# A change to a kernel

A Trainium2 kernel in raw Bass. Each change is traced through the code before it is run; then its result is given, and at the end why.

## The inputs

From the reference program:

~~~python
D_MODEL = 1024
BATCH = 1
SEQ = 1024
DEPTH = 1
GLA_HEADS = 4
GLA_DK = 64
GLA_DV = 128
GLA_RANK = 16
GLA_TAU = 16.0
GLA_CHUNK = 64
SGU_GROUPS = 4
SGU_DC = 128
SGU_CHUNK = 128
D_FF = 4 * D_MODEL
EPS = 1e-6
GLA_QK = GLA_HEADS * GLA_DK
GLA_V = GLA_HEADS * GLA_DV
SGU_W = SGU_GROUPS * SGU_DC
D_MIX = GLA_V + SGU_W
IN_SIZES = (GLA_QK, GLA_QK, GLA_V, GLA_V, GLA_RANK, GLA_RANK, SGU_W, SGU_W)
D_IN = GLA_QK * 2 + GLA_V * 2 + GLA_RANK * 2 + SGU_W * 2
SPLIT_POINTS = (GLA_QK, 2 * GLA_QK, 2 * GLA_QK + GLA_V, 2 * GLA_QK + 2 * GLA_V,
                2 * GLA_QK + 2 * GLA_V + GLA_RANK, 2 * GLA_QK + 2 * GLA_V + 2 * GLA_RANK,
                2 * GLA_QK + 2 * GLA_V + 2 * GLA_RANK + SGU_W)
_first_inputs = first_inputs
_narrow_inputs = first_inputs
D_MIX_2 = 2 * D_MODEL
D_SSM = D_MIX_2 // 2
SSM_HEAD_DIM = 64
SSM_HEADS = D_SSM // SSM_HEAD_DIM
SSM_GROUPS = 2
SSM_HEADS_PER_GROUP = SSM_HEADS // SSM_GROUPS
D_STATE = 128
D_CONV = 5
CHUNK = 128
def setup_inputs(seed=0):
    out = dict(first_inputs(seed))
    for name, value in second_inputs(seed + 1).items():
        if name != "x":
            out[name + "_2"] = value
    for name, value in third_inputs(seed + 2).items():
        if name != "x":
            out[name + "_3"] = value
    return out
def setup_inputs(seed=0):
    import zlib
    import numpy as np
    out = dict(_drawn_inputs(seed))
    spreads = {}
    factors = {}
    for name, (base, spread) in spreads.items():
        noise = np.random.default_rng([zlib.crc32(name.encode()), seed]).standard_normal(out[name].shape)
        drawn = base * np.exp(spread * noise) if base else spread * noise
        out[name] = __import__('jax').numpy.asarray(drawn.astype(out[name].dtype))
    for name, factor in factors.items():
        out[name] = (out[name] * factor).astype(out[name].dtype)
    return out
~~~

## The kernel

This version passes the check below. Parts that the changes do not touch are left out, as marked.

~~~python
import math
from contextlib import ExitStack
from itertools import chain, islice
import numpy as np
import concourse.bass as bass
from concourse import mybir
F32 = mybir.dt.float32
F32R = mybir.dt.float32r
I32 = mybir.dt.int32
ALU = mybir.AluOpType
ACT = mybir.ActivationFunctionType
AX = mybir.AxisListType
ADD, SUB, MUL, MAX, MIN = ALU.add, ALU.subtract, ALU.mult, ALU.max, ALU.min
ALPHA = 2.0 ** 0.25
S = 1024
NT = 8
class Table:
    def __init__(self, sems):
        self.sems, self.at, self.frees = sems, {}, {}
# ... lines 20 to 23 left out
    def inc(self, sem, *event, free=None):
        n = self.n[sem] = self.n.get(sem, 0) + 1
        self.at[event] = (self.sems[sem], n)
        if free is not None:
            self.freed_by.setdefault(free, []).append((self.sems[sem], n))
        return self.sems[sem], 1
    def now(self, sem, *event):
        self.at[event] = (self.sems[sem], self.n.get(sem, 0))
    def last(self, sem):
        return self.sems[sem], self.n.get(sem, 0)
# ... lines 34 to 39 left out
    def also(self, sem, free):
        self.freed_by.setdefault(free, []).append(self.last(sem))
# ... lines 42 to 46 left out
        self.at[event] = (self.sems[sem], n)
# ... lines 48 to 53 left out
        self.tiles, self.place, self.prev = tiles, {}, {}
# ... lines 55 to 57 left out
    def take(self, key, hold=False):
        for _ in self.tiles:
            self.i = (self.i + 1) % len(self.tiles)
            if self.i not in self.held:
                break
        else:
            raise RuntimeError("no buffer is free")
        if hold:
            self.held.add(self.i)
        return self.put(self.i, key)
    def put(self, i, key):
        self.place[key], self.prev[key], self.cur[i] = i, self.cur[i], key
        return self.tiles[i]
    def drop(self, *key):
        self.held.discard(self.place[key])
    def of(self, *key):
        return self.tiles[self.place.get(key, 0)]
# ... lines 75 to 82 left out
    def __init__(self, i, at, queue=None):
        self.i, self.at, self.queue, self.seen = i, at, queue, {}
    def wait_ge(self, sem, n):
        if n > self.seen.get(id(sem), 0):
            self.i.wait_ge(sem, n)
            self.seen[id(sem)] = n
    def take(self, ring, *key, hold=False):
        t = ring.take(key, hold)
        self.vacant(ring, *key)
        return t
# ... lines 93 to 95 left out
    def dma(self, out, in_, *event, free=None):
        sem = self.at.next_dma(self.queue)
        self.wait_ge(*self.at.last(sem))
        self.i.dma_start(out, in_).then_inc(*self.at.landed(sem, *event, free=free))
# ... lines 100 to 106 left out
        self.activation, self.copy, self.mul = i.activation, i.copy, i.mul
# ... lines 108 to 118 left out
        self.tensor_tensor, self.memset, self.affine_select, self.iota = (i.tensor_tensor, i.memset,
                                                                          i.affine_select, i.iota)
# ... lines 121 to 123 left out
def weave(*parts):
    live = [[g, n, 0] for g, n in parts]
    while live:
        x = min(live, key=lambda x: (x[2] + 0.5) / x[1])
        x[2] += 1
        try:
            next(x[0])
        except StopIteration:
            live.remove(x)
def steps(g):
    for _ in g:
        pass
# ... lines 136 to 143 left out
def mms(e, out, pairs, first=True, last=True):
    n, ins = len(pairs), None
    for j, (l, r) in enumerate(pairs):
        ins = e.matmul(out, l, r, start=(first and j == 0), stop=(last and j == n - 1), skip_group_check=True)
    return ins
def half(th):
    return slice(th * 512, th * 512 + 512)
# ... lines 151 to 155 left out
def program(nc, A, out, ctx):
    names = [0]
    def sbt(c, shape, dt=F32):
        names[0] += 1
        return c.enter_context(nc.sbuf_tensor(f"t{names[0]}", shape, dt))
# ... lines 161 to 163 left out
    ZG = dram("zg_scratch", [1024, S], F32, kind="Internal").ap()
# ... lines 165 to 169 left out
    at = Table({k: ctx.enter_context(nc.semaphore(n)) for k, n in sems.items()})
# ... lines 171 to 177 left out
    ident = sbt(ctx, [128, 128])
# ... lines 179 to 184 left out
    PD = Ring([ctx.enter_context(nc.psum_tensor(f"pd{i}", [128, 512], F32)) for i in range(4)])
    PQt = [ctx.enter_context(nc.psum_tensor(f"pq{i}", [128, 1024], F32)) for i in range(2)]
    PB = Ring([PQt[0][:, 0:512], PQt[0][:, 512:1024], PQt[1][:, 0:512], PQt[1][:, 512:1024]])
    rings = [PD, PB]
    def ring(c, n, shape, dt=F32):
        r = Ring([sbt(c, shape, dt) for _ in range(n)])
        rings.append(r)
        return r
# ... lines 193 to 202 left out
    def pe_unit(e, W, parts, k0=0, k=8):
        i, c = turn("pe"), sum(n for _, n in parts)
        if i == len(units):
            pieces, o = [], 0
            for c0, n in parts:
                src = W[k0 * 128:(k0 + k) * 128, c0:c0 + n].rearrange("(k p) c -> p k c", p=128)
                pieces.append((WR[i % 3][:, 0:k * c].rearrange("p (k c) -> p k c", k=k)[:, :, o:o + n], src))
                o += n
            units.append((k * c, pieces))
        e.wait_ge(*at["wh", i])
        e.wait_ge(*at["wl", i])
        return Unit(i, k, c)
    def pe_done(u):
        at.now("pe", "w_used", u.i)
    def act_unit(e):
        n = turn("act")
        for i in ([0, 1] if n == 0 else [n + 1]):
            if i < len(units):
                e.wait_ge(*at["w_landed", i])
                if i >= 2:
                    e.wait_ge(*at["w_used", i - 2])
                z = units[i][0]
                e.activation(WH[i % 2][:, 0:z], WR[i % 3][:, 0:z], ACT.Copy).then_inc(*at.inc("wh", "wh", i))
    def dve_unit(e):
        n = turn("dve")
        for i in ([0, 1] if n == 0 else [n + 1]):
            if i < len(units):
                z = units[i][0]
                e.wait_ge(*at["w_landed", i])
                e.wait_ge(*at["wh", i])
                e.tensor_tensor(WL[i % 3][:, 0:z], WR[i % 3][:, 0:z], WH[i % 2][:, 0:z].bitcast(F32),
                                SUB).then_inc(*at.inc("wl", "wl", i))
    def sp_unit(e):
        n = turn("sp")
        for i in ([0, 1, 2] if n == 0 else [n + 2]):
            if i < len(units):
                if i >= 3:
                    e.wait_ge(*at["w_used", i - 3])
                for dst, src in units[i][1]:
                    e.i.dma_start(dst, src).then_inc(*at.landed(f"wr{i % 3}", "w_landed", i))
    def fm(e, u, m0, th, v, *key):
        b = e.take(PD, *key)
        for k in range(8):
            e.wait_ge(*at["HTh", v, k, th])
            e.wait_ge(*at["HTl", v, k, th])
            ins = mms(e, b[:, :], three(u.h[:, k, m0:m0 + 128], u.l[:, k, m0:m0 + 128],
                                        HTh[:, k, half(th)], HTl[:, k, half(th)]), first=k == 0, last=k == 7)
        ins.then_inc(*at.inc("pe", *key))
# ... lines 251 to 287 left out
    for i, parts in enumerate(COLS):
# ... lines 289 to 293 left out
    def pc(name, i=0):
        c = col[name] + i
        return PC[:, c:c + 1]
    ph = ExitStack()
# ... lines 298 to 301 left out
    def pool_setup(e):
        e.memset(ident[:, :], 0.0).then_inc(*at.inc("pool", "z"))
        e.wait_ge(*at["z"])
        e.affine_select(out=ident[:, :], in_=ident[:, :], compare_op=ALU.not_equal, fill=1.0,
                        base=0, pattern=[[-1, 128]], channel_multiplier=1).then_inc(*at.inc("pool", "ident"))
# ... lines 307 to 312 left out
        for i, parts in enumerate(COLS):
# ... lines 314 to 321 left out
        for i, parts in enumerate(COLS):
# ... lines 323 to 369 left out
    def dve_rstd(e, v, th):
        sl = slice(16 + th * 4, 20 + th * 4)
        e.wait_ge(*at["ss", v, th * 4 + 3])
        e.tensor_scalar(st[:, sl], ss[:, sl], 1.0 / 1024, 1e-6, MUL, ADD).then_inc(*at.inc("dve", "ms", v, th))
    def pool_rstd(e, v, th):
        sl = slice(16 + th * 4, 20 + th * 4)
# ... lines 376 to 401 left out
        for th in range(2):
# ... lines 403 to 405 left out
        for th in range(2):
            act_squares(e, X, v, th, ready)
        for th in range(2):
# ... lines 409 to 425 left out
        for th in range(2):
# ... lines 427 to 485 left out
        for _ in range(n):
            turns(e)
    x_in = A["x"][0]
    ph = ExitStack()
# ... lines 490 to 492 left out
    ph = ExitStack()
# ... lines 494 to 518 left out
    def pool_gla_setup(e):
# ... lines 520 to 525 left out
        for hf in range(2):
            r = slice(64 * hf, 64 * hf + 64)
            e.affine_select(out=mk[r, 0, :], in_=mk[r, 0, :], compare_op=ALU.is_ge, fill=0.0,
                            base=0, pattern=[[1, 64]], channel_multiplier=-1).then_inc(*at.inc("pool", "mka", hf))
            e.affine_select(out=mk[r, 1, :], in_=mk[r, 1, :], compare_op=ALU.is_gt, fill=0.0,
                            base=0, pattern=[[-1, 64]], channel_multiplier=1).then_inc(*at.inc("pool", "mkb", hf))
# ... lines 532 to 540 left out
        for th in range(2):
# ... lines 542 to 545 left out
        for th in range(2):
# ... lines 547 to 550 left out
        for th in range(2):
# ... lines 552 to 556 left out
        for th in range(2):
# ... lines 558 to 561 left out
        for th in range(2):
# ... lines 563 to 611 left out
        for _, pieces in ahead(n):
# ... lines 613 to 624 left out
        for _, pieces in ahead(n):
# ... lines 626 to 630 left out
        for _, pieces in ahead(n):
# ... lines 632 to 639 left out
    def pe_gla(e, pt, d):
        for th in range(2):
# ... lines 642 to 650 left out
        for th in range(2):
# ... lines 652 to 678 left out
        for hh in range(2):
            r = slice(64 * hh, 64 * hh + 64)
            for th in range(2):
# ... lines 682 to 685 left out
                for j in range(4):
                    tt = th * 4 + j
                    mms(e, b[:, j * 128:(j + 1) * 128], [(Am[:, hh, tt, :], vt[:, tt, hh * 128:(hh + 1) * 128])],
                        last=False)
# ... lines 690 to 697 left out
        for th in range(2):
# ... lines 699 to 711 left out
        e.activation(GE, GE, ACT.Exp, scale=-1.0).then_inc(*at.inc("act", "zexp", pt, d))
        e.wait_ge(*at.last("act"))
        e.activation(GE, GE, ACT.Ln, bias=1.0).then_inc(*at.inc("act", "zln", pt, d))
# ... lines 715 to 720 left out
        e.activation(GE, GD, ACT.Exp, scale=-1.0).then_inc(*at.inc("act", "ek", pt, d))
# ... lines 722 to 729 left out
        for th in range(2):
# ... lines 731 to 733 left out
        for _ in range(10):
# ... lines 735 to 826 left out
        for _ in range(4):
# ... lines 828 to 854 left out
    def idle(n):
        for _ in range(n):
            yield
# ... lines 858 to 889 left out
    ph = ExitStack()
    X1 = sbt(ph, [128, NT, 1024])
    ph2 = ExitStack()
# ... lines 893 to 900 left out
    ph2 = ExitStack()
# ... lines 902 to 1024 left out
        for th in range(2):
# ... lines 1026 to 1041 left out
        for th in range(2):
            act_squares(e, X1, "f1", th, lambda tt: ("xadd", 15, tt, 1))
        for th in range(2):
# ... lines 1045 to 1056 left out
        for th in range(2):
# ... lines 1058 to 1088 left out
        for th in range(2):
# ... lines 1090 to 1106 left out
        for th in range(2):
# ... lines 1108 to 1117 left out
        for th in range(2):
# ... lines 1119 to 1130 left out
    ph = ExitStack()
# ... lines 1132 to 1174 left out
    def pool_ssm_setup(e):
        e.affine_select(out=Uinc[:, :], in_=ones[:, :], compare_op=ALU.is_ge, fill=0.0,
                        base=0, pattern=[[1, 128]], channel_multiplier=-1).then_inc(*at.inc("pool", "Uinc"))
        e.affine_select(out=Linc[:, :], in_=ones[:, :], compare_op=ALU.is_ge, fill=0.0,
                        base=0, pattern=[[-1, 128]], channel_multiplier=1).then_inc(*at.inc("pool", "Linc"))
# ... lines 1180 to 1188 left out
        for th in range(2):
# ... lines 1190 to 1219 left out
        for th in range(2):
# ... lines 1221 to 1227 left out
        e.activation(flat(wd), flat(wd), ACT.Exp, scale=-1.0).then_inc(*at.inc("act", "dtexp"))
        yield
        e.wait_ge(*at.last("act"))
        e.activation(flat(wd), flat(wd), ACT.Ln, bias=1.0).then_inc(*at.inc("act", "dtln"))
# ... lines 1232 to 1277 left out
    def pe_ssm_late(e, m):
        for th in range(2):
# ... lines 1280 to 1288 left out
            else:
# ... lines 1290 to 1293 left out
                for j in range(4):
                    sl = tile(th * 4 + j)
# ... lines 1296 to 1317 left out
        for th in range(2):
# ... lines 1319 to 1336 left out
        for _, ms in dense_ms(i):
# ... lines 1338 to 1371 left out
        for th in range(2):
# ... lines 1373 to 1388 left out
        for _, ms in dense_ms(i):
# ... lines 1390 to 1405 left out
        for _, ms in dense_ms(i):
# ... lines 1407 to 1669 left out
    def ssm_stage(e, who, steps_, dense, end, scan, gate, out_, mul=None):
        weave((steps_(e), 32), (dense(e, 0), 32))
        steps(end(e, 0))
        for i in range(4):
            ytok = [("skip", i, tt) for tt in range(NT)]
            if i != 2:
                side = ssm_side(e, i, gate, dense, end)
# ... lines 1677 to 1681 left out
            if i % 2 == 1:
                side = ssm_side(e, 2, gate, dense, end) if i == 1 else iter(())
# ... lines 1684 to 1689 left out
    def act_stage_ssm(e):
        def mul(e, i, ytok):
            for n in range(2):
                Acc.drop("zg", i, n)
        ssm_stage(e, "act", act_ssm_steps, act_ssm_dense, act_ssm_dense_end,
                  lambda e, i, y_: act_ssm_scan(e, i), act_ssm_gate,
                  act_ssm_out, mul=mul)
    def dve_stage_ssm(e):
        dve_ssm_setup(e)
        ssm_stage(e, "dve", dve_ssm_steps, dve_ssm_dense, no(2), dve_ssm_scan, dve_ssm_gate, dve_ssm_out,
                  mul=dve_ssm_mul)
# ... lines 1701 to 1713 left out
    ph = ExitStack()
    WD = 1920
    bias = sbt(ph, [128, WD])
# ... lines 1717 to 1739 left out
        for th in range(2):
# ... lines 1741 to 1747 left out
        for th in range(2):
# ... lines 1749 to 1751 left out
    def act_att_vg(e, h):
        gT, vt_ = AB[h % 2]
        act_unit(e)
        for th in range(2):
            vT = e.take(tmp, "avc", h, th)
# ... lines 1757 to 1765 left out
        for th in range(2):
# ... lines 1767 to 1780 left out
    def act_att_qk(e, h):
        act_unit(e)
        for m in (1, 0):
            for th in range(2):
                sl, b = half(th), PD.of("aqk", h, m, th)
# ... lines 1786 to 1796 left out
    def dve_att_qk(e, h):
        dve_unit(e)
        for m in (1, 0):
            for th in range(2):
                sl, b = half(th), PD.of("aqk", h, m, th)
# ... lines 1802 to 1857 left out
    def act_att(e, h):
# ... lines 1859 to 1877 left out
        for tt in range(NT):
# ... lines 1879 to 1890 left out
            if tt % 4 == 3:
# ... lines 1892 to 1900 left out
                e.activation(q[:, :], PD.of("oms", h, th)[:, :], ACT.Ln, scale=1.0 / 128,
                             bias=epsc[:, 0:1]).then_inc(
# ... lines 1903 to 1906 left out
    def dve_att(e, h):
        gT, vt_ = AB[h % 2]
        def scores(tt):
# ... lines 1910 to 1912 left out
            for r in range(2):
                e.wait_ge(*at["scores", h, tt, r])
                e.tensor_tensor_reduce(out=s[:, r, :], in0=PQt[r][:, :],
                                       in1=bias[:, 896 - 128 * tt:896 - 128 * tt + 1024], scale=0.125, scalar=-3.0e38,
                                       op0=ADD, op1=MAX, accum_out=x[:, r:r + 1]).then_inc(
# ... lines 1918 to 1926 left out
        def mixed(tt):
# ... lines 1928 to 1930 left out
            e.scalar_tensor_tensor(s[:, 0, :], s[:, 1, :], x[:, 5:6], s[:, 0, :], MUL, ADD).then_inc(
# ... lines 1932 to 1937 left out
        for tt in range(NT):
# ... lines 1939 to 1951 left out
            if tt % 4 == 3:
# ... lines 1953 to 1957 left out
                e.scalar_tensor_tensor(gs, tmp.of("o", h, th)[:, :], pc("subln"), gs, MUL, MUL).then_inc(
# ... lines 1959 to 1991 left out
    def turn_then(turns, n):
        def g(e, h):
            turns(e)
            for _ in range(n):
                yield
        return g
# ... lines 1998 to 2007 left out
    ph = ExitStack()
# ... lines 2009 to 2012 left out
    def act_out2(e):
# ... lines 2014 to 2017 left out
        units_only(e, act_unit, 4)
        act_load_ht(e, stage2, "o2b", lambda k: ("y2b", k), ("proj", "o2a", 3, 3))
        units_only(e, act_unit, 4)
# ... lines 2021 to 2035 left out
        for th in range(2):
            e.wait_ge(*at["var", "ln2", th])
            e.tensor_tensor(st[:, th * 4:th * 4 + 4], st[:, th * 4:th * 4 + 4], nhalf[:, 0:4], ALU.pow).then_inc(
                *at.inc("pool", "lstd", "ln2", th))
        pool_ln_shift(e, X2, lnb, "ln2", ("lnb",))
        pool_norm(e, 3)
    def sp_out2(e):
        sp_load_x(e, X2, XD, "x2")
        e.dma(lng[:, :], A["ln_g_2"][0].partition_broadcast(128), "lng")
        e.dma(lnb[:, :], A["ln_b_2"][0].partition_broadcast(128), "lnb")
        units_only(e, sp_unit, 8)
# ... lines 2047 to 2063 stand in the diff
    def pe_conv_dense(e, g):
        u = pe_unit(e, W3in, [(g * 128, 128), (1024 + g * 128, 128)])
        for th in range(2):
            fm(e, u, 128, th, 3, "cglu", g, th)
            yield
# ... lines 2069 to 2265 stand in the diff
        e.wait_ge(*at["lbm"])
        e.tensor_tensor(lb[:, :], l0, lb1[:, :], SUB).then_inc(*at.inc("dve", "lb0"))
        e.wait_ge(*at["lb0"])
        e.tensor_tensor(lb1[:, :], l1, lb1[:, :], SUB).then_inc(*at.inc("dve", "lb1"))
        e.wait_ge(*at["lbe1"])
        e.tensor_tensor(lb1[:, :], lb[:, :], lb1[:, :], ADD).then_inc(*at.inc("dve", "lbs"))
        e.wait_ge(*at["lbs"])
        e.reciprocal(lb1[:, :], lb1[:, :]).then_inc(*at.inc("dve", "lbr"))
        e.wait_ge(*at["lbr"])
# ... lines 2275 to 2280 stand in the diff
        e.activation(lb1[:, :], lb1[:, :], ACT.Exp).then_inc(*at.inc("act", "lbe1"))
    def pe_rec_dense(e, h):
        u = pe_unit(e, W3in, [(4096 + h * 128, 128), (3072 + h * 128, 128)])
        for m0, name in ((0, "hf"), (128, "hq")):
            for th in range(2):
                fm(e, u, m0, th, 3, name, h, th)
                yield
        pe_done(u)
        u = pe_unit(e, W3in, [(5120 + h * 128, 128), (6144 + h * 128, 128)])
        for m0, name in ((128, "hg"), (0, "hv")):
            for th in range(2):
                fm(e, u, m0, th, 3, name, h, th)
                yield
        pe_done(u)
        for th in range(2):
            b = e.take(PD, "hvT", h, th)
            e.wait_ge(*at["hvc", h, 1])
            transposed(e, b, [vT[:, tile(th * 4 + j)] for j in range(4)]).then_inc(*at.inc("pe", "hvT", h, th))
            yield
    def act_rec_dense(e, h):
        qT_, kT_, bT, gT, vt_ = RB[h % 2]
# ... lines 2302 to 2305 left out
        act_unit(e)
        for th in range(2):
            sl, b = half(th), PD.of("hf", h, th)
            e.wait_ge(*at["hf", h, th])
            vacant()
            e.activation(bT[:, sl], b[:, :], ACT.Sigmoid).then_inc(*at.inc("act", "hfs", h, th))
            e.activation(kT_[:, sl], b[:, :], ACT.Sigmoid, scale=-1.0).then_inc(
                *at.inc("act", "hks", h, th, free=("hf", h, th)))
            yield
        for th in range(2):
            e.wait_ge(*at["hq", h, th])
            e.activation(qT_[:, half(th)], PD.of("hq", h, th)[:, :], ACT.Silu).then_inc(
# ... lines 2318 to 2320 left out
        for th in range(2):
# ... lines 2322 to 2324 left out
            e.activation(gT[:, half(th)], PD.of("hg", h, th)[:, :], ACT.Silu).then_inc(
                *at.inc("act", "hgs", h, th, free=("hg", h, th)))
            yield
        for th in range(2):
# ... lines 2329 to 2331 left out
            e.copy(vT[:, half(th)], PD.of("hv", h, th)[:, :]).then_inc(*at.inc("act", "hvc", h, th, free=("hv", h, th)))
            yield
        for th in range(2):
# ... lines 2335 to 2338 left out
    def rec_dense_turns(turns):
        def g(e, h):
            turns(e)
            yield from idle(4)
            turns(e)
            yield from idle(6)
        return g
# ... lines 2346 to 2355 left out
    def pe_rec(e, h):
        q, k, bb_, gT, v = RB[h % 2]
        def back(l):
            for th in range(2):
# ... lines 2360 to 2363 left out
                for j in range(4):
                    sl = tile(th * 4 + j)
# ... lines 2366 to 2374 left out
        for th in range(2):
            b = e.take(PB, "hkT", h, th)
            e.wait_ge(*at["hkd", h])
            transposed(e, b, [Dr_.of("kd", h)[:, tile(th * 4 + j)] for j in range(4)]).then_inc(
# ... lines 2379 to 2384 left out
        for th in range(2):
# ... lines 2386 to 2399 left out
                    pairs.append((z[:, tile(tt)], Sr.of("S", h, tt - 1)[:, :]))
# ... lines 2401 to 2431 left out
        for th in range(2):
# ... lines 2433 to 2436 left out
        for th in range(2):
# ... lines 2438 to 2444 left out
    def pool_rec(e, h):
        q, k, bb_, gT, v = RB[h % 2]
        def front(l):
            z, dd = Zr.of("z", h, l), Dr_.of("d", h, l)
            w_ = LV[l]
# ... lines 2450 to 2462 left out
    def dve_rec(e, h):
        q, k, bb_, gT, v = RB[h % 2]
        Dr_.take(("ln", h))
        for th in range(2):
            e.wait_ge(*at["hvt", h, th])
        e.wait_ge(*at["lbc"])
        e.tensor_scalar(bb_[:, :], bb_[:, :], lb1[:, h:h + 1], lb[:, h:h + 1], MUL, ADD).then_inc(
            *at.inc("dve", "hf1", h))
        e.tensor_scalar(k[:, :], k[:, :], lb1[:, h:h + 1], None, MUL).then_inc(*at.inc("dve", "hk2", h))
# ... lines 2472 to 2474 left out
        e.wait_ge(*at["M128"])
        e.tensor_tensor_scan(bb_[:, :], M128[:, :], Dr_.of("ln", h)[:, :], 0.0, op0=MUL, op1=ADD).then_inc(
            *at.inc("dve", "hb", h, free=("ln", h)))
        yield
        def front(l):
            w_ = LV[l]
            nb = S // (2 * w_)
# ... lines 2482 to 2486 left out
            e.tensor_tensor(v4(dd[:, :], w_)[:, :, 0, :], bc(ref, [128, nb, w_]), bv[:, :, 0, :], SUB).then_inc(
                *at.inc("dve", "hd0", h, l))
            e.tensor_tensor(v4(dd[:, :], w_)[:, :, 1, :], bv[:, :, 1, :], bc(ref, [128, nb, w_]), SUB).then_inc(
# ... lines 2490 to 2506 left out
        e.tensor_tensor(dd[:, :].rearrange("p (c t) -> p c t", t=128), bc(bv[:, :, 127:128], [128, 8, 128]), bv,
                        SUB).then_inc(*at.inc("dve", "hend", h))
# ... lines 2509 to 2514 left out
        for th in range(2):
            yield
        Dr_.drop("kd", h)
        for th in range(2):
# ... lines 2519 to 2530 left out
                        ins = e.scalar_tensor_tensor(sn[:, :], Sr.of("S", h, tt - 1)[:, :], dec3[:, tt:tt + 1], kv,
                                                     MUL, ADD)
# ... lines 2533 to 2546 left out
    def dve_rec_out(e, h):
        gT = RB[h % 2][3]
        s = Dr_.take(("hsq", h), hold=True)
        yield
        dve_heads_mean(e, 8, 128, four8(s), 1e-6, "rec", h)
        at.also("dve", ("hsq", h))
        Dr_.drop("hsq", h)
        yield
        yield
        dve_heads_scale(e, O3[:, :, :], 8, 128, "rec", h)
        yield
        yield
        for th in range(2):
            gs = gT[:, half(th)]
            e.wait_ge(*at["hoT", h, th])
            e.scalar_tensor_tensor(gs, PB.of("hoT", h, th), pc("ong", h), gs, MUL, MUL).then_inc(
                *at.inc("dve", "hy", h, th, free=("hoT", h, th)))
            yield
    def pool_rec_out(e, h):
# ... lines 2566 to 2568 left out
        yield from idle(5)
    def pe_rec_out(e, h):
        yield from idle(4)
        for th in range(2):
            b = e.take(PB, "hoT", h, th)
            e.wait_ge(*at["hn", "rec", h])
            transposed(e, b, [O3[:, th * 4 + j, :] for j in range(4)]).then_inc(*at.inc("pe", "hoT", h, th))
            yield
        yield
    def sp_rec_out(e, h):
        yield from idle(7)
        r = (8 + h) * 128
# ... lines 2581 to 2587 stand in the diff
                parts.append((out_(e, h - 1), 16))
            if h < 7:
                parts.append((dense(e, h + 1), 10))
            weave(*parts)
        steps(out_(e, 7))
    def marked(g, who, h):
        yield from g
        if who:
            at.now(who, "rec_end", h, who)
# ... lines 2597 to 2609 stand in the diff
    ph = ExitStack()
    X3 = sbt(ph, [128, NT, 1024])
    ph2 = ExitStack()
    stage3 = [sbt(ph2, [128, S]) for _ in range(8)]
    ph2.close()
    ph2 = ExitStack()
    pin = sbt(ph2, [128, NT, 256])
    Ph = sbt(ph2, [128, 2, S], F32R)
    Pl = sbt(ph2, [128, 2, S], F32R)
    gtr = ring(ph2, 8, [128, 512])
    fg3 = sbt(ph2, [128, 1024])
    ph2.close()
    ph.close()
    def loaded(v):
        return lambda k: [("HTh", v, k, 0), ("HTl", v, k, 0)]
    def act_out3(e):
        act_fetch(e, stage3, YC, "yca", lambda k: [("yc", k)], lambda k: [])
        act_load_ht(e, stage3, "o3a", lambda k: ("yca", k), ("stage", "rec", "pe"))
        act_fetch(e, stage3, ZG, "zga", lambda k: [("zg3", k)], loaded("o3a"))
        units_only(e, act_unit, 4)
        act_load_ht(e, stage3, "o3b", lambda k: ("pwz", k), ("pw", 3, 1, 1))
        act_fetch(e, stage3, YM[1024:2048, :], "yha", lambda k: [("yh", k)], loaded("o3b"))
        units_only(e, act_unit, 4)
        act_load_ht(e, stage3, "o3c", lambda k: ("yha", k), ("proj", "o3b", 3, 3))
        units_only(e, act_unit, 4)
        act_norm(e, X3, 4, lambda tt: ("added", "o3c", 3, tt // 2), "peg")
    def dve_out3(e):
        dve_load_ht(e, stage3, "o3a", lambda k: ("yca", k), ("stage", "rec", "pe"))
        for n in range(4):
            dve_unit(e)
            for m in range(2):
                k = n * 2 + m
                for th in range(2):
# ... lines 2643 to 2645 left out
                    e.scalar_tensor_tensor(o, PD.of("pw", n, m, th)[:, :], pc("bpw", k), o, ADD, MUL).then_inc(
# ... lines 2647 to 2675 left out
    def pe_final(e):
# ... lines 2677 to 2681 left out
        for n in range(4):
# ... lines 2683 to 2687 left out
            for t4 in range(4):
# ... lines 2689 to 2692 left out
                for j in range(2):
                    sl = tile(2 * t4 + j)
# ... lines 2695 to 2702 left out
    def act_final(e):
# ... lines 2704 to 2708 left out
        for n in range(4):
            act_unit(e)
            for t4 in range(4):
                gt = e.take(gtr, "gt", n, t4)
                e.wait_ge(*at["pg", n, t4])
                e.activation(gt[:, :], PD.of("pg", n, t4)[:, :], ACT.Sigmoid).then_inc(
                    *at.inc("act", "gt", n, t4, free=("pg", n, t4)))
            act_unit(e)
        for th in range(2):
            act_squares(e, X3, "f3", th, lambda tt: ("padd", 3, tt // 2))
    def dve_final(e):
        for k in range(2):
            for th in range(2):
                sl = half(th)
                e.wait_ge(*at["Ph", k, th])
                e.tensor_tensor(Pl[:, k, sl], PB.of("pT", k, th), Ph[:, k, sl].bitcast(F32), SUB).then_inc(
# ... lines 2725 to 2855 left out
    def pool_program(e):
# ... lines 2857 to 2867 left out
        ended("sgu", "pool")
        fence(e, "sgu")
        pool_mlp(e)
        ended("mlp", "pool")
        fence(e, "mlp")
        pool_stage_ssm(e)
        ended("ssm", "pool")
        fence(e, "ssm")
        pool_att(e)
        ended("att", "pool")
        fence(e, "att")
# ... lines 2879 to 2885 stand in the diff
        ended("rec", "pool")
        fence(e, "rec")
        pool_out3(e)
        ended("out3", "pool")
        fence(e, "out3")
        pool_final(e)
    def sp_program(e):
        own = ["wr0", "wr1", "wr2"] + [f"sp{i}" for i in range(RING["sp"])]
        sp_setup(e)
        ended("setup", *own)
# ... lines 2896 to 2933 left out
    at.frees = at.freed_by
# ... lines 2935 to 2978 left out
~~~

## The check

Each version is built for the chip and then run in the instruction-level simulator with its race detector on. The run must end, and the outputs must be finite and agree with the reference within bounds. A version can fail by a data race, a semaphore race, a deadlock, NaN or inf, wrong values, a read of memory that it has not written, or a refusal by the build. The simulator fills memory that was never written with NaN and refuses most reads of bytes that still belong to an earlier tile.

## Change 1, to the kernel above

~~~diff
--- before.py
+++ after.py
@@ -2047,17 +2047,40 @@
         sp_store_x(e, X2, XD, lambda tt: ("ln2", tt), "xd2")
     W3in = A["w_in_3"][0]
     ph = ExitStack()
-    Pad = ring(ph, 2, [128, S + 30])
-    Acc3 = ring(ph, 2, [128, S])
-    Sg3 = ring(ph, 6, [128, S])
-    c128 = sbt(ph, [128, 128])
-    eps3 = sbt(ph, [128, 1])
+    M128 = sbt(ph, [128, S])
+    lb, lb1 = sbt(ph, [128, 8]), sbt(ph, [128, 8])
+    Mi = sbt(ph, [128, 8, 128], I32)
+    Mf = sbt(ph, [128, 7, 128])
+    At = sbt(ph, [128, NT, 128])
+    vT = sbt(ph, [128, S])
+    Sr = ring(ph, 2, [128, 128])
+    dec3 = sbt(ph, [128, 8])
+    RB = [[sbt(ph, [128, S]) for _ in range(4)] + [sbt(ph, [128, NT, 128])]]
+    ph2 = ExitStack()
+    Pad = ring(ph2, 2, [128, S + 30])
+    Acc3 = ring(ph2, 2, [128, S])
+    Tap = ring(ph2, 3, [128, S])
+    Sum3 = ring(ph2, 2, [128, S])
+    Sg3 = ring(ph2, 5, [128, S])
+    c128 = sbt(ph2, [128, 128])
+    eps3 = sbt(ph2, [128, 1])
+    ph2.close()
+    ph2 = ExitStack()
+    RB.append([sbt(ph2, [128, S]) for _ in range(4)] + [sbt(ph2, [128, NT, 128])])
+    Dr_ = ring(ph2, 3, [128, S])
+    Zr = ring(ph2, 3, [128, S])
+    kdt3 = sbt(ph2, [128, NT, 128])
+    O3 = sbt(ph2, [128, NT, 128])
+    ph2.close()
     ph.close()
+    LV = [64, 32, 16, 8, 4, 2, 1]
+    AT_ = 10
     def taps(k, g):
         return pc("cw3a", 8 * k + g) if k < 16 else pc("cw3b", 8 * (k - 16) + g)
-    def pool_conv(e):
-        for i, p in enumerate(Pad.tiles):
-            e.memset(p[:, 0:30], 0.0).then_inc(*at.inc("pool", "pad3", i))
+    def both(*key):
+        i = PB.place.get((*key, 0), 0)
+        assert i % 2 == 0
+        return PQt[i // 2][:, :]
     def dve_conv_setup(e):
         e.memset(c128[:, :], 1.0 / 128).then_inc(*at.inc("dve", "c128"))
         e.memset(eps3[:, :], 1e-6).then_inc(*at.inc("dve", "eps3"))
@@ -2069,197 +2092,220 @@
             fm(e, u, 0, th, 3, "cval", g, th)
             yield
         pe_done(u)
-    def act_conv_dense(e, g):
-        act_unit(e)
-        sg = e.take(Sg3, "cglu", g, hold=True)
-        for th in range(2):
-            e.wait_ge(*at["cglu", g, th])
-            e.activation(sg[:, half(th)], PD.of("cglu", g, th)[:, :], ACT.Sigmoid).then_inc(
-                *at.inc("act", "csig", g, th, free=("cglu", g, th)))
-            yield
-            yield
-        Sg3.drop("cglu", g)
-    def dve_conv_dense(e, g):
-        dve_unit(e)
-        p = e.take(Pad, "cpad", g)
-        for th in range(2):
-            yield
-            e.wait_ge(*at["csig", g, th])
-            e.wait_ge(*at["cval", g, th])
-            e.wait_ge(*at["pad3", 1])
-            e.tensor_tensor(p[:, 30 + th * 512:30 + th * 512 + 512], PD.of("cval", g, th)[:, :],
-                            Sg3.of("cglu", g)[:, half(th)], MUL).then_inc(
-                *at.inc("dve", "cin", g, th, free=("cval", g, th)))
-            yield
-        at.also("dve", ("cglu", g))
+    def pe_conv_side(e, g):
+        if g < 7:
+            yield from pe_conv_dense(e, g + 1)
+        if g >= 0:
+            u = pe_unit(e, W3in, [(2048 + g * 128, 128)])
+            for th in range(2):
+                fm(e, u, 0, th, 3, "cz", g, th)
+                yield
+            pe_done(u)
+    def act_conv_side(e, g):
+        if g < 7:
+            act_unit(e)
+            sg = e.take(Sg3, "cglu", g + 1)
+            for th in range(2):
+                yield
+                e.wait_ge(*at["cglu", g + 1, th])
+                e.activation(sg[:, half(th)], PD.of("cglu", g + 1, th)[:, :], ACT.Sigmoid).then_inc(
+                    *at.inc("act", "csig", g + 1, th, free=("cglu", g + 1, th)))
+                yield
+        if g >= 0:
+            act_unit(e)
+            sg = e.take(Sg3, "cz", g)
+            for th in range(2):
+                yield
+                e.wait_ge(*at["cz", g, th])
+                e.activation(sg[:, half(th)], PD.of("cz", g, th)[:, :], ACT.Silu).then_inc(
+                    *at.inc("act", "czs", g, th, free=("cz", g, th)))
+    def dve_conv_side(e, g):
+        if g < 7:
+            dve_unit(e)
+            p = e.take(Pad, "cpad", g + 1)
+            yield
+            for th in range(2):
+                yield
+                e.wait_ge(*at["csig", g + 1, th])
+                e.wait_ge(*at["cval", g + 1, th])
+                e.wait_ge(*at["pad3", 1])
+                e.tensor_tensor(p[:, 30 + th * 512:30 + th * 512 + 512], PD.of("cval", g + 1, th)[:, :],
+                                Sg3.of("cglu", g + 1)[:, half(th)], MUL).then_inc(
+                    *at.inc("dve", "cin", g + 1, th, free=("cval", g + 1, th)))
+                yield
+            at.also("dve", ("cglu", g + 1))
+        if g >= 0:
+            dve_unit(e)
+            yield
+    def sp_conv_side(e, g):
+        if g < 7:
+            sp_unit(e)
+            yield
+            yield
+        if g > 0:
+            sp_gate3(e, g - 1)
+        yield
+        yield
+        if g >= 0:
+            sp_unit(e)
+            yield
+    def sp_gate3(e, g):
+        e.wait_ge(*at["czs", g, 1])
+        e.dma(ZG[g * 128:(g + 1) * 128, :], Sg3.of("cz", g)[:, :], "zg3", g, free=("cz", g))
     def act_conv_light(e, g):
-        a = e.take(Acc3, "cacc", g)
         p = Pad.of("cpad", g)
         e.wait_ge(*at["cin", g, 1])
-        e.activation(a[:, :], p[:, 0:S], ACT.Identity, scale=taps(0, g), bias=pc("cb3", g)).then_inc(
-            *at.inc("act", "ctap0", g))
-        yield from idle(30)
+        for k in range(AT_):
+            m = e.take(Tap, "ctap", g, k)
+            if k == 0:
+                e.activation(m[:, :], p[:, 0:S], ACT.Identity, scale=taps(0, g), bias=pc("cb3", g)).then_inc(
+                    *at.inc("act", "ctap", g, 0))
+            else:
+                e.mul(m[:, :], p[:, k:k + S], taps(k, g)).then_inc(*at.inc("act", "ctap", g, k))
+            yield from idle(3)
+        at.also("act", ("cpad", g))
+    def pool_conv_light(e, g):
+        c = e.take(Sum3, "csum", g)
+        e.wait_ge(*at["ctap", g, 0])
+        e.wait_ge(*at["ctap", g, 1])
+        e.tensor_tensor(c[:, :], Tap.of("ctap", g, 0)[:, :], Tap.of("ctap", g, 1)[:, :], ADD).then_inc(
+            *at.inc("pool", "csum", g, 1, free=("ctap", g, 0)))
+        at.also("pool", ("ctap", g, 1))
+        for k in range(2, AT_):
+            e.wait_ge(*at["ctap", g, k])
+            e.wait_ge(*at["csum", g, k - 1])
+            e.tensor_tensor(c[:, :], c[:, :], Tap.of("ctap", g, k)[:, :], ADD).then_inc(
+                *at.inc("pool", "csum", g, k, free=("ctap", g, k)))
     def dve_conv_light(e, g):
-        a, p = Acc3.of("cacc", g), Pad.of("cpad", g)
-        e.wait_ge(*at["ctap0", g])
-        for k in range(1, 31):
-            if k > 1:
-                e.wait_ge(*at["ctaps", g])
+        p = Pad.of("cpad", g)
+        a = e.take(Acc3, "cacc", g)
+        for th in range(2):
+            e.wait_ge(*at["cin", g, th])
+        e.tensor_scalar(a[:, :], p[:, AT_:AT_ + S], taps(AT_, g), None, MUL).then_inc(*at.inc("dve", "ctaps", g))
+        yield
+        for k in range(AT_ + 1, 31):
+            e.wait_ge(*at["ctaps", g])
             e.scalar_tensor_tensor(a[:, :], p[:, k:k + S], taps(k, g), a[:, :], MUL, ADD).then_inc(
                 *at.inc("dve", "ctaps", g))
             yield
         at.also("dve", ("cpad", g))
+        e.wait_ge(*at["csum", g, AT_ - 1])
+        e.wait_ge(*at["ctaps", g])
+        e.scalar_tensor_tensor(a[:, :], Sum3.of("csum", g)[:, :], 1.0, a[:, :], MUL, ADD).then_inc(
+            *at.inc("dve", "call", g, free=("csum", g)))
+        yield
     def pe_conv_tail(e, g):
         a, sg = Acc3.of("cacc", g), Sg3.of("cy", g)
         yield
+        b = [e.take(PB, "cmu", g, th) for th in range(2)]
         e.wait_ge(*at["c128"])
-        for th in range(2):
-            b = e.take(PB, "cmu", g, th)
-            e.wait_ge(*at["ctaps", g])
-            mms(e, b[:, :], [(c128[:, :], a[:, half(th)])]).then_inc(*at.inc("pe", "cmu", g, th))
-            yield
-            yield
-            b = e.take(PB, "cvar", g, th)
-            e.wait_ge(*at["csq", g, th])
-            mms(e, b[:, :], [(c128[:, :], sg[:, half(th)])]).then_inc(*at.inc("pe", "cvar", g, th))
-            yield
-            yield
-            yield
+        e.wait_ge(*at["call", g])
+        for th in range(2):
+            ins = mms(e, b[th][:, :], [(c128[:, :], a[:, half(th)])])
+        ins.then_inc(*at.inc("pe", "cmu", g))
+        yield
+        yield
+        yield
+        b = [e.take(PB, "cvar", g, th) for th in range(2)]
+        e.wait_ge(*at["csq", g])
+        for th in range(2):
+            ins = mms(e, b[th][:, :], [(c128[:, :], sg[:, half(th)])])
+        ins.then_inc(*at.inc("pe", "cvar", g))
+        yield from idle(5)
     def act_conv_tail(e, g):
         a = Acc3.of("cacc", g)
-        sg = e.take(Sg3, "cy", g, hold=True)
-        yield
-        for th in range(2):
-            sl = half(th)
-            yield
-            e.wait_ge(*at["ccen", g, th])
-            e.activation(sg[:, sl], a[:, sl], ACT.Square).then_inc(*at.inc("act", "csq", g, th))
-            yield
-            e.wait_ge(*at["cvar", g, th])
-            e.wait_ge(*at["eps3"])
-            e.activation(sg[:, sl], PB.of("cvar", g, th), ACT.Ln, bias=eps3[:, 0:1]).then_inc(
-                *at.inc("act", "cln", g, th, free=("cvar", g, th)))
-            e.wait_ge(*at["cln", g, th])
-            e.activation(sg[:, sl], sg[:, sl], ACT.Exp, scale=-0.5).then_inc(*at.inc("act", "crs", g, th))
-            yield
-            yield
-            e.wait_ge(*at["cnrm", g, th])
-            e.activation(sg[:, sl], a[:, sl], ACT.Silu, scale=pc("cng", g), bias=pc("cnb", g)).then_inc(
-                *at.inc("act", "cy", g, th))
-            yield
+        yield from idle(3)
+        sg = e.take(Sg3, "cy", g)
+        e.wait_ge(*at["ccen", g])
+        e.activation(sg[:, :], a[:, :], ACT.Square).then_inc(*at.inc("act", "csq", g))
+        yield
+        yield
+        e.wait_ge(*at["cvar", g])
+        e.wait_ge(*at["eps3"])
+        e.activation(sg[:, :], both("cvar", g), ACT.Ln, bias=eps3[:, 0:1]).then_inc(
+            *at.inc("act", "cln", g, free=("cvar", g, 0)))
+        at.also("act", ("cvar", g, 1))
+        e.wait_ge(*at["cln", g])
+        e.activation(sg[:, :], sg[:, :], ACT.Exp, scale=-0.5).then_inc(*at.inc("act", "crs", g))
+        yield
+        yield
+        e.wait_ge(*at["cnrm", g])
+        e.activation(sg[:, :], a[:, :], ACT.Silu, scale=pc("cng", g), bias=pc("cnb", g)).then_inc(
+            *at.inc("act", "cy", g))
         at.also("act", ("cacc", g))
-        Sg3.drop("cy", g)
+        yield
+        yield
     def dve_conv_tail(e, g):
         a, sg = Acc3.of("cacc", g), Sg3.of("cy", g)
         yield
-        for th in range(2):
-            sl = half(th)
-            e.wait_ge(*at["cmu", g, th])
-            e.tensor_tensor(a[:, sl], a[:, sl], PB.of("cmu", g, th), SUB).then_inc(
-                *at.inc("dve", "ccen", g, th, free=("cmu", g, th)))
-            yield
-            yield
-            yield
-            e.wait_ge(*at["ccen", g, th])
-            e.wait_ge(*at["crs", g, th])
-            e.tensor_tensor(a[:, sl], a[:, sl], sg[:, sl], MUL).then_inc(*at.inc("dve", "cnrm", g, th))
-            yield
-            yield
+        yield
+        e.wait_ge(*at["cmu", g])
+        e.tensor_tensor(a[:, :], a[:, :], both("cmu", g), SUB).then_inc(*at.inc("dve", "ccen", g, free=("cmu", g, 0)))
+        at.also("dve", ("cmu", g, 1))
+        yield from idle(4)
+        e.wait_ge(*at["ccen", g])
+        e.wait_ge(*at["crs", g])
+        e.scalar_tensor_tensor(a[:, :], a[:, :], 1.0, sg[:, :], MUL, MUL).then_inc(*at.inc("dve", "cnrm", g))
+        yield from idle(3)
     def sp_conv_tail(e, g):
-        yield from idle(11)
-        e.wait_ge(*at["cy", g, 1])
+        yield from idle(8)
+        e.wait_ge(*at["cy", g])
         e.dma(YC[g * 128:(g + 1) * 128, :], Sg3.of("cy", g)[:, :], "yc", g, free=("cy", g))
-    def pe_gate3(e, n):
-        u = pe_unit(e, W3in, [(2048 + n * 256, 256)])
-        for m in range(2):
-            for th in range(2):
-                fm(e, u, m * 128, th, 3, "cz", n, m, th)
-                yield
-        pe_done(u)
-    def act_gate3(e, n):
-        act_unit(e)
-        for m in range(2):
-            sg = e.take(Sg3, "cz", n, m, hold=True)
-            for th in range(2):
-                e.wait_ge(*at["cz", n, m, th])
-                e.activation(sg[:, half(th)], PD.of("cz", n, m, th)[:, :], ACT.Silu).then_inc(
-                    *at.inc("act", "czs", n, m, th, free=("cz", n, m, th)))
-                if th == 1:
-                    Sg3.drop("cz", n, m)
-                yield
-    def sp_gate3(e, n):
-        sp_unit(e)
-        for m in range(2):
-            yield
-            yield
-            r = (n * 2 + m) * 128
-            e.wait_ge(*at["czs", n, m, 1])
-            e.dma(ZG[r:r + 128, :], Sg3.of("cz", n, m)[:, :], "zg3", n * 2 + m, free=("cz", n, m))
-    def conv_stage(e, dense, light, tail, gate):
-        def side(g):
-            if g % 2 == 1:
-                yield from gate(e, g // 2)
-            if g < 7:
-                yield from dense(e, g + 1)
-        steps(dense(e, 0))
+        yield
+    def conv_stage(e, light, n, side, tail, rec0):
+        steps(side(e, -1))
+        r = rec0(e, 0)
         for g in range(8):
-            parts = [(light(e, g), 31), (side(g), 7 if g % 2 else 4)]
+            s_ = side(e, g)
+            parts = [(light(e, g), n), (chain(s_, islice(r, 4)) if g == 7 else s_, 6)]
             if g > 0:
-                parts.append((tail(e, g - 1), 14))
+                parts.append((tail(e, g - 1), 9))
             weave(*parts)
-        steps(tail(e, 7))
+        weave((tail(e, 7), 9), (r, 6))
+    def no_light(e, g):
+        return idle(30)
     def pe_stage_conv(e):
-        conv_stage(e, pe_conv_dense, lambda e, g: idle(30), pe_conv_tail, pe_gate3)
+        if PB.i % 2 == 0:
+            e.take(PB, "left out, so that two halves are one tile")
+        conv_stage(e, no_light, 30, pe_conv_side, pe_conv_tail, pe_rec_dense)
     def act_stage_conv(e):
-        conv_stage(e, act_conv_dense, act_conv_light, act_conv_tail, act_gate3)
+        act_rec_setup(e)
+        conv_stage(e, act_conv_light, 30, act_conv_side, act_conv_tail, act_rec_dense)
     def dve_stage_conv(e):
         dve_conv_setup(e)
-        conv_stage(e, dve_conv_dense, dve_conv_light, dve_conv_tail, turn_then(dve_unit, 4))
+        dve_rec_setup(e)
+        conv_stage(e, dve_conv_light, 32 - AT_, dve_conv_side, dve_conv_tail, rec_dense_turns(dve_unit))
+        dve_rec_masks(e)
+    def pool_stage_conv(e):
+        for i, p in enumerate(Pad.tiles):
+            e.memset(p[:, 0:30], 0.0).then_inc(*at.inc("pool", "pad3", i))
+        pool_rec_setup(e)
+        for g in range(8):
+            pool_conv_light(e, g)
     def sp_stage_conv(e):
-        conv_stage(e, turn_then(sp_unit, 4), lambda e, g: idle(30), sp_conv_tail, sp_gate3)
-    ph = ExitStack()
-    M128 = sbt(ph, [128, S])
-    lb, lb1 = sbt(ph, [128, 8]), sbt(ph, [128, 8])
-    Mi = sbt(ph, [128, 8, 128], I32)
-    Mf = sbt(ph, [128, 128])
-    RB = [[sbt(ph, [128, S]) for _ in range(4)] + [sbt(ph, [128, NT, 128])] for _ in range(2)]
-    vT = sbt(ph, [128, S])
-    Dr_ = ring(ph, 3, [128, S])
-    Zr = ring(ph, 3, [128, S])
-    At = sbt(ph, [128, NT, 128])
-    kdt3 = sbt(ph, [128, NT, 128])
-    O3 = sbt(ph, [128, NT, 128])
-    Sr = ring(ph, 2, [128, 128])
-    dec3 = sbt(ph, [128, 8])
-    ph.close()
-    LV = [64, 32, 16, 8, 4, 2, 1]
+        conv_stage(e, no_light, 30, sp_conv_side, sp_conv_tail, rec_dense_turns(sp_unit))
+        sp_gate3(e, 7)
     def pool_rec_setup(e):
         e.memset(M128[:, :], 1.0).then_inc(*at.inc("pool", "M128a"))
         e.wait_ge(*at["M128a"])
         e.memset(M128[:, :].rearrange("p (c t) -> p c t", t=128)[:, :, 0:1], 0.0).then_inc(*at.inc("pool", "M128"))
         for l, w_ in enumerate(LV):
             nb = 64 // w_
-            mfv = Mf[:, :].rearrange("p (b h t) -> p b h t", b=nb, h=2)
-            if l:
-                e.wait_ge(*at["Mi", l - 1])
-            e.wait_ge(*at.last("pool"))
-            e.memset(Mf[:, :], 0.0).then_inc(*at.inc("pool", "Mf0", l))
-            e.wait_ge(*at.last("pool"))
+            mf = Mf[:, l, :]
+            mfv = mf.rearrange("p (b h t) -> p b h t", b=nb, h=2)
+            e.memset(mf, 0.0).then_inc(*at.inc("pool", "Mf0", l))
+            e.wait_ge(*at["Mf0", l])
             e.memset(mfv[:, :, 1, :], 1.0).then_inc(*at.inc("pool", "Mf1", l))
-            e.wait_ge(*at.last("pool"))
-            e.affine_select(out=Mf[:, :], in_=Mf[:, :], compare_op=ALU.is_ge, fill=0.0, base=0,
+            e.wait_ge(*at["Mf1", l])
+            e.affine_select(out=mf, in_=mf, compare_op=ALU.is_ge, fill=0.0, base=0,
                             pattern=[[-2 * w_, nb], [0, 2 * w_]], channel_multiplier=1).then_inc(
                 *at.inc("pool", "Mf2", l))
-            e.wait_ge(*at.last("pool"))
-            e.affine_select(out=Mf[:, :], in_=Mf[:, :], compare_op=ALU.is_ge, fill=0.0, base=w_ - 1,
+            e.wait_ge(*at["Mf2", l])
+            e.affine_select(out=mf, in_=mf, compare_op=ALU.is_ge, fill=0.0, base=w_ - 1,
                             pattern=[[2 * w_, nb], [0, 2 * w_]], channel_multiplier=-1).then_inc(
                 *at.inc("pool", "Mf", l))
         e.memset(At[:, :, :], 0.0).then_inc(*at.inc("pool", "At0"))
     def dve_rec_setup(e):
-        for l in range(7):
-            e.wait_ge(*at["Mf", l])
-            e.tensor_copy(Mi[:, l, :], Mf[:, :]).then_inc(*at.inc("dve", "Mi", l))
-        e.tensor_copy(Mi[:, 7, :], ident[:, :]).then_inc(*at.inc("dve", "Mi", 7))
         l0 = PC[:, col["lb0"]:col["lb0"] + 8]
         l1 = PC[:, col["lb1"]:col["lb1"] + 8]
         e.tensor_tensor(lb1[:, :], l0, l1, MAX).then_inc(*at.inc("dve", "lbm"))
@@ -2275,6 +2321,10 @@
         e.tensor_tensor(lb[:, :], lb[:, :], lb1[:, :], MUL).then_inc(*at.inc("dve", "lb"))
         e.wait_ge(*at["lb"])
         e.tensor_scalar(lb1[:, :], lb[:, :], -1.0, 1.0, MUL, ADD).then_inc(*at.inc("dve", "lbc"))
+    def dve_rec_masks(e):
+        e.wait_ge(*at["Mf", 6])
+        e.tensor_copy(Mi[:, 0:7, :], Mf[:, :, :]).then_inc(*at.inc("dve", "Mi", 6))
+        e.tensor_copy(Mi[:, 7, :], ident[:, :]).then_inc(*at.inc("dve", "Mi", 7))
     def act_rec_setup(e):
         e.wait_ge(*at["lb1"])
         e.activation(lb[:, :], lb[:, :], ACT.Exp).then_inc(*at.inc("act", "lbe0"))
@@ -2581,7 +2631,6 @@
         e.wait_ge(*at["hy", h, 1])
         e.dma(YM[r:r + 128, :], RB[h % 2][3][:, :], "yh", h)
     def rec_stage(e, who, dense, rec, out_):
-        steps(dense(e, 0))
         for h in range(8):
             parts = [(marked(rec(e, h), who, h), 42)]
             if h > 0:
@@ -2597,13 +2646,10 @@
     def pe_stage_rec(e):
         rec_stage(e, "pe", pe_rec_dense, pe_rec, pe_rec_out)
     def act_stage_rec(e):
-        act_rec_setup(e)
         rec_stage(e, "act", act_rec_dense, act_rec, act_rec_out)
     def dve_stage_rec(e):
-        dve_rec_setup(e)
         rec_stage(e, "dve", rec_dense_turns(dve_unit), dve_rec, dve_rec_out)
     def pool_stage_rec(e):
-        pool_rec_setup(e)
         rec_stage(e, "pool", no(10), pool_rec, pool_rec_out)
     def sp_stage_rec(e):
         rec_stage(e, None, rec_dense_turns(sp_unit), no(38), sp_rec_out)
@@ -2879,7 +2925,7 @@
         pool_out2(e)
         ended("out2", "pool")
         fence(e, "out2")
-        pool_conv(e)
+        pool_stage_conv(e)
         ended("conv", "pool")
         fence(e, "conv")
         pool_stage_rec(e)
~~~

### Trace

1. The hunks, in order.
- Allocation: M128, lb, lb1, Mi, Mf (now [128,7,128]), At, vT, Sr, dec3 and RB[0] move into an outer `ph`. Pad, Acc3, Tap(3), Sum3(2), Sg3(5), c128 and eps3 form one inner `ph2`. RB[1], Dr_, Zr, kdt3 and O3 form a second `ph2` over the same bytes.
- `both` gives a whole PQt tile, two banks.
- Side functions: one 256-column and one 128-column weight unit per g, using PD, Sg3 and Pad.
- Light: taps 0..9 on ACT into Tap, summed by Pool into Sum3; taps 10..30 on DVE into Acc3.
- Tail: cmu and cvar in two-bank form. Key "cz" becomes (g), with ZG rows g*128.
- Stage: head 0 of the rec dense work is woven in at g=7 and after it.
- Setup: Mf is kept per level and `Mi[:, 0:7, :]` is made from it by one copy; both now run in the conv stage.
- Rec stage: the setup calls and `steps(dense(e, 0))` are removed. `pool_stage_conv` replaces `pool_conv`.

2. Space. The outer part is 4096+64+4096+3584+4096+4096+1024+32+20480 = 41568 bytes per partition. The conv part is 8432+8192+12288+8192+20480+512+4 = 58100. The peak is 99668. The second inner part is 53248, giving 94816. The old rec stage took 91744, so the region grows by 7924 over that. The sizes and aliasing of WR, WH, WL, PC and the largest other stage are left out, so the total cannot be formed. This stays a risk, with no printed line against it.

3. Does head 0's early work touch bytes of the conv buffers? `pe_rec_dense` and the printed parts of `act_rec_dense` use PD, which is in PSUM, and RB[0] and vT, both in the outer `ph`. Dr_, Zr, O3 and RB[1] are first used in the rec stage, after `fence(e, "conv")`. The setup writes (M128, Mf, At, lb) come after `fence(e, "out2")`. No overlap is found.

4. `both` parity. If `PB.i` is even, one take makes it odd, and then cmu takes an even and an odd index and cvar the next two. Each tail makes four takes on a four-tile ring, and the woven rec work takes only PD. So cmu,0 is always even, and its pair is one PQt tile. The skipped tile's take itself waits for its previous user, so its missing release loses no ordering. The lookup in `vacant` is left out. DVE reads both banks after `at["cmu", g]`, put on the second matmul; the Trainium skill's TensorE page says matmuls complete in program order. Both halves are released by `free=("cmu", g, 0)` and `at.also("dve", ("cmu", g, 1))`, and likewise for cvar on ACT. The other PQt tile lies in other banks, so no bank is shared.

5. Light, g=0. ACT writes ctap 0,1,2 into slots 0,1,2. Tap 3 takes slot 0 and needs ctap 0 released. Pool's csum 1 carries that release and waits taps 0 and 1. Tap 4 needs `at.also("pool", ("ctap", g, 1))`, the same increment. Tap 9 needs ctap 6, released by csum 6. Pool's in-place adds wait `at["csum", g, k - 1]`. Sum3 at g=2 waits "call" 0. At g=7 Pool waits "call" 5, already behind DVE.

6. DVE. `tensor_scalar` handles tap 10 (`pc("cw3a", 80 + g)`), then k=11..30 makes twenty steps, each waiting the renewed `("ctaps", g)`. Taps are thus 0..9 plus 10..30, each once, with bias in tap 0. "call" waits csum 9 and ctaps before adding. The wait on both cin halves orders DVE's own read after write. Steps number 1+20+1 = 22 = `32 - AT_`.

7. Pad. Is it overwritten while ACT still reads it? `at.also("act", ("cpad", g))` follows tap 9 and `at.also("dve", ...)` follows tap 30. cpad g+1 reuses g-1's slot and takes both releases. Columns 0:30 are zeroed once, data starts at 30, and the last read is 30+1024 = 1054, the tile width. ACT's wait on cin 1 covers the memset, because DVE waited `pad3, 1`. Closed.

8. Sg3 without holds. Fractional times put the ACT takes at cglu g+1 (.083), cy g-1 (.389), cz g (.75). Five takes earlier lie, for cglu g+1, cy g-3; for cy g-1, cz g-2; for cz g, cglu g. Their readers are the yc DMA of iteration g-2, `sp_gate3(e, g - 2)` in side g-1, and DVE's product in iteration g-1. All are earlier. cz 6 is stored in side 7 and cz 7 by the final `sp_gate3(e, 7)`. ZG rows and "zg3" keys 0..7 match the fetch in out3.

9. Is there a cycle in the tail for a middle g? PE issues cmu at .167, DVE ccen at .278, ACT csq at .389, PE cvar at .5, ACT Ln/Exp at .611, DVE cnrm at .722, ACT Silu at .833, SP DMA at .944. The side has cglu 0 at .083, csig 0 at .25, cval 0 and cin 0 at .417, csig 1 at .583, cin 1 at .75, cz 0 at .75, czs 0 at .917. Each producer is at or before its consumer, and each engine's earlier waits have smaller times. PD with four tiles: cz 0 needs cglu 0, released at .25; the next cval 0 needs cz 0. No cycle.

10. Hazards in the tail. csq overwrites nothing still read. Ln follows cvar, the PE read of sg. Silu overwrites sg after cnrm, its reader. `a` is released after "cy" by `at.also("act", ("cacc", g))`, and DVE's take two groups later waits on it.

11. Weight units. Each engine makes one turn in side(-1), two in g=0..6, and one in g=7: 16, as PE opens 8 dense and 8 cz units. ACT at the cz turn converts the next dense unit and needs the current dense unit used, which PE marks at .75 with its last increment at or before cval 1. The SP wait is the same kind. At g=7, `islice(r, 4)` takes exactly four steps: hf and hq on PE, four idles on DVE and SP. The remaining six run beside tail 7; hvT at .75 needs hvc 1 at .583. Every turn appears once, so removing `steps(dense(e, 0))` balances.

12. Setup order. ACT starts with `act_rec_setup`, which waits "lb1"; DVE runs `dve_rec_setup` before its first side step, needing only lbe0/lbe1. No cycle with csig. The Mf rows are separate now, so the removed wait on `("Mi", l - 1)` protected a reuse that no longer exists. The mask copy waits `("Mf", 6)`, Pool's last mask increment, each level chained by its own waits. Mi events 0..5 vanish; whether a left-out line of `dve_rec` waits on them cannot be seen.

13. Weighing. No printed line gives a race, a cycle or a wrong tap. The riskiest new access is the two-bank read through `both`, closed by the parity take at the start of `pe_stage_conv` and the paired takes. Remaining risks are the unseen space total and the unseen Mi waits. The version is expected to pass.

Verdict before the run: it passes the check (chance of passing: 77 in 100).

### Result

The version deadlocked.

~~~text
DeadlockException: Deadlock detected!
simulate(): machine quiescent with 64 timeline(s) still parked — deadlock:
  core 0 I-15080: parked on SemWait { wait: SyncWait { sync_type: semaphore, id: 101, ant_name: Some("s_scalar_wrote"), wait_mode: sem_ge_imm, wait_value: Some(1366), wait_reg: None }, receive_overhead_ns: 29 }
  core
~~~

## Trying a fix

The visible wait is for count 1366 on `s_scalar_wrote`; its owner is not shown and the rest is cut. At g=7, `dve_conv_side` yields once, so the chained head-0 generator starts at slot 1.5/6 = .25. Its `dve_unit` waits for `wh` of head 0's second unit. ACT makes that at 2.5/6 = .417, after PE marks cz 7 used. But ACT's `csq` 6, at 3.5/9 = .389, first waits for `ccen` 6, which DVE issues at 2.5/9 = .278, behind its blocked wait. DVE and ACT form a cycle; PE's `cvar` and Pool's taps then starve on ACT. The `islice(r, 4)` chain set it off. DVE needs a second side step, as PE and ACT have; SP's turn at .583 is late enough.

~~~diff
--- before.py
+++ after.py
@@ -2138,4 +2138,6 @@
             dve_unit(e)
             yield
+            if g == 7:
+                yield
     def sp_conv_side(e, g):
         if g < 7:
~~~

DVE now issues `ccen` 6 at .278 before the head-0 weight turn at .417. ACT can pass `csq` 6, and PE has released cz 7 at its own .417 step. DVE uses exactly six side steps at g=7, and its next turn stays in the last tail. No buffer or increment is added. The main risks are the left-out placement of ACT's second `act_unit`, likely at its fifth step, and a race or wrong value that the deadlock hid. Chance of passing: 84 in 100.

The patched version passed the check.

The run confirms that one extra DVE side step at g = 7 cures the deadlock; the patched version was not run on a chip. DVE's first head-0 weight turn gives up one side slot of lead, and no part of the change is lost. One idle step put before `islice(r, 4)` on DVE alone, in `conv_stage`, would serve equally. The forecast's placing of ACT's second `act_unit` was a guess at left-out lines.

## Why change 1 failed

A generator's first `next` runs everything up to its first `yield`, blocking waits included, and each engine takes its waits in program order. Before the change `steps(dense(e, 0))` ran head 0's turns in the rec stage, with no conv tail between them.

A chip would hang too (not run): these are real semaphore waits, and the Trainium skill's page on hangs lists unsatisfiable waits as a cause.

The trace in hindsight. Step 11 went wrong. It took `islice(r, 4)` on DVE and SP as "four idles" and balanced the number of turns without placing them in time. The first `next` of `rec_dense_turns` runs `turns(e)` before its first idle.

Step 9 laid out the order for a middle g only, where DVE's second turn comes at .917, after ACT's at .75. It never redid the table for g = 7, although it already held the two decisive tail numbers, those of ccen and csq. Two smaller entries of step 9 are also wrong, without bearing on the deadlock: PE issues cval 0 at .25, not .417, and on the four-tile PD ring it is the next cglu 1 that reuses the tile of cz 0, while the next cval 0 reuses that of cval 1.

Both side generators, `dve_conv_side` with its single `yield` after the last `dve_unit(e)` and `act_conv_side` with a `yield` before each cz wait, are printed, so the difference in steps could be read from the code. The patched version gives DVE the second step.

Step 13 is wrong in saying that no printed line gives a cycle. Its named risk, the two-bank read, was not the fault.

To carry over. When a generator from the next stage is chained into a weave, tabulate the last iteration for every engine separately, including blocking calls made before the first `yield`, and check that nothing a wait needs depends, directly or through other engines, on work that the waiting engine issues only after that wait. Reaching a wait before its producer is harmless otherwise.
